# A change to a kernel

A Trainium2 kernel in Tile for eight cores. Each change is traced through the code before it is run; then its result is given, and at the end why.

## The inputs

From the reference program:

~~~python
D_MODEL = 1024
BATCH = 1
SEQ = 1024
DEPTH = 2
CHUNK = 64
SB_BLOCK = 128
EPS = 1e-6
GLA_HEADS = 4
GLA_HEAD_K = 64
GLA_HEAD_V = 128
GLA_DK = GLA_HEADS * GLA_HEAD_K
GLA_DV = GLA_HEADS * GLA_HEAD_V
GLA_GATE_RANK = 16
GLA_GATE_NORMALIZER = 16.0
SB_HEADS = 8
SB_HEAD_DIM = 64
SB_D = SB_HEADS * SB_HEAD_DIM
MIX_WIDTH = GLA_DV + SB_D
IN_WIDTH = 2 * GLA_DK + 2 * GLA_DV + GLA_GATE_RANK + 3 * SB_D
CONV_WIDTH = 31
D_FF = -(-8 * D_MODEL // (3 * 256)) * 256
N_EVEN = (DEPTH + 1) // 2
N_ODD = DEPTH // 2
kernel_name = "hybrid_gla_stickbreaking_conformer_trunk"
_drawn_inputs = setup_float32
def setup_float32(seed: int = 0) -> dict:
    key = jax.random.key(0)
    ks = iter(jax.random.split(key, 32))
    def nrm(shape, scale):
        return jax.random.normal(next(ks), shape, jnp.float32) * scale
    def gain(shape):
        return 1.0 + nrm(shape, 0.05)
    return {
        "x": nrm((BATCH, SEQ, D_MODEL), 1.0),
        "mix_norm": gain((DEPTH, D_MODEL)),
        "ffn_norm": gain((DEPTH, D_MODEL)),
        "hy_w_in": nrm((N_EVEN, D_MODEL, IN_WIDTH), D_MODEL ** -0.5),
        "hy_w_gate2": nrm((N_EVEN, GLA_GATE_RANK, GLA_DK), GLA_GATE_RANK ** -0.5),
        "hy_b_gate": nrm((N_EVEN, GLA_DK), 0.1),
        "hy_gla_norm": gain((N_EVEN, GLA_HEAD_V)),
        "hy_sb_q_norm": gain((N_EVEN, SB_HEAD_DIM)),
        "hy_sb_k_norm": gain((N_EVEN, SB_HEAD_DIM)),
        "hy_w_out": nrm((N_EVEN, MIX_WIDTH, D_MODEL), MIX_WIDTH ** -0.5),
        "cv_w_pw1": nrm((N_ODD, D_MODEL, 2 * D_MODEL), D_MODEL ** -0.5),
        "cv_b_pw1": nrm((N_ODD, 2 * D_MODEL), 0.02),
        "cv_w_dw": nrm((N_ODD, CONV_WIDTH, D_MODEL), CONV_WIDTH ** -0.5),
        "cv_b_dw": nrm((N_ODD, D_MODEL), 0.02),
        "cv_ln_g": gain((N_ODD, D_MODEL)),
        "cv_ln_b": nrm((N_ODD, D_MODEL), 0.02),
        "cv_w_pw2": nrm((N_ODD, D_MODEL, D_MODEL), D_MODEL ** -0.5),
        "cv_b_pw2": nrm((N_ODD, D_MODEL), 0.02),
        "ffn_w_gate": nrm((DEPTH, D_MODEL, D_FF), D_MODEL ** -0.5),
        "ffn_w_up": nrm((DEPTH, D_MODEL, D_FF), D_MODEL ** -0.5),
        "ffn_w_down": nrm((DEPTH, D_FF, D_MODEL), D_FF ** -0.5),
    }
def setup_float32(seed=0):
    import zlib
    import numpy as np
    out = dict(_drawn_inputs(seed))
    spreads = {}
    factors = {'hy_b_gate': 2.747,
     'hy_sb_q_norm': 5.062,
     'hy_sb_k_norm': 5.589,
     'cv_b_pw1': 5.86,
     'cv_b_dw': 3.184,
     'cv_ln_b': 6.247,
     'cv_b_pw2': 3.855,
     'hy_gla_norm': 2.747,
     'cv_ln_g': 2.872}
    for name, (base, spread) in spreads.items():
        noise = np.random.default_rng([zlib.crc32(name.encode()), seed]).standard_normal(out[name].shape)
        drawn = base * np.exp(spread * noise) if base else spread * noise
        out[name] = __import__('jax').numpy.asarray(drawn.astype(out[name].dtype))
    for name, factor in factors.items():
        out[name] = (out[name] * factor).astype(out[name].dtype)
    return out
def setup_inputs():
    return {k: jnp.asarray(v).astype(jnp.bfloat16) for k, v in setup_float32(0).items()}
~~~

## The kernel

This version passes the check below. Parts that the changes do not touch are left out, as marked.

~~~python
from contextlib import ExitStack
import concourse.bass as bass
from concourse import mybir
from concourse.libnrt import Fabric, PhysicalAddress
from concourse.replica_groups import logical_to_physical_core_id
BF = mybir.dt.bfloat16
F16 = mybir.dt.float16
F32 = mybir.dt.float32
ACT = mybir.ActivationFunctionType
ALU = mybir.AluOpType
AX = mybir.AxisListType
ENG = mybir.EngineType
POOL = ENG.Pool
# ... lines 14 to 19 stand in the diff
def core_addr(arm, r):
    node = arm.node_id_4
    base = arm.logical - arm.logical % 8
    phys = logical_to_physical_core_id(base + r, node, trn_type="TRN2")
    pa = PhysicalAddress.from_phys(phys, node_id=node)
    mask = Fabric.Trn2.get_dma_mask(arm.pa.rid, int(arm.pa.se_id), pa.rid, int(pa.se_id))
    return pa, mask
def split_engines(masks, n):
    got = [0] * len(masks)
    free = 0xFFFF
    for i in sorted(range(len(masks)), key=lambda i: bin(masks[i]).count("1")):
        for _ in range(n):
# ... lines 32 to 41 left out
def transfer(pa, mask, dst, src, sem):
    return bass.RemoteDMATransfer(
        dma_engine_mask=mask,
        srcs=[src],
        dsts=[bass.Dst(dst, rid=pa.rid, pnc=pa.pnc, write_sem=sem.sem)],
        alu_op=bass.HOSTGEN_ALU_COPY,
    )
def a2a(tc, dst, src):
    with tc.collective(replica_groups=GROUPS, shared_outs=[dst], sems=1) as cc:
        (recv,) = cc.sems
        for arm in tc.SwitchCoreId([POOL], n=256):
            me = arm.logical % 8
            peers = [core_addr(arm, r) for r in range(8)]
            engines = split_engines([m for _, m in peers], 2)
            cc.remote_dma_fused([transfer(peers[r][0], engines[r], dst[:, me], src[:, r], recv) for r in range(8)])
        cc.wait_inc(recv, 16, acquire=[dst])
def kernel(tc, ins, outs):
    nc = tc.nc
    out = outs[0]
    P = 128
    es = ExitStack()
    with es:
        es.enter_context(tc.manual_schedule(engines={ENG.PE, ENG.Activation, ENG.DVE, ENG.Pool}))
        cst = es.enter_context(tc.tile_pool(name="cst", bufs=1))
        wring = es.enter_context(tc.tile_pool(name="wring", bufs=BUFS))
        pers = es.enter_context(tc.tile_pool(name="pers", bufs=1))
        es_a = ExitStack()
        pa = es_a.enter_context(tc.tile_pool(name="pa", bufs=1))
        pa2 = es_a.enter_context(tc.tile_pool(name="pa2", bufs=2))
        es_p = ExitStack()
        pp = es_p.enter_context(tc.tile_pool(name="pp", bufs=1))
        psA = es_a.enter_context(tc.tile_pool(name="psA", bufs=2, space=bass.MemoryType.PSUM))
        psZ = es_a.enter_context(tc.tile_pool(name="psZ", bufs=3, space=bass.MemoryType.PSUM))
        psO = es_a.enter_context(tc.tile_pool(name="psO", bufs=1, space=bass.MemoryType.PSUM))
        pid = nc.sync.partition_id()
        h64 = (pid // 2) * 64
        c64 = pid * 64
        w_in = ins["hy_w_in"]
# ... lines 80 to 103 stand in the diff
        ones = cst.tile([P, P], BF, name="ones")
        nc.vector.memset(ones[:], 1.0)
        epsc = cst.tile([P, 4], F32, name="epsc")
        nc.vector.memset(epsc[:, 2:3], EPS)
        nc.vector.memset(epsc[:, 3:4], -0.5)
        negtri = pa.tile([P, P], BF, name="negtri")
        nc.vector.memset(negtri[:], -1.0)
        nc.gpsimd.affine_select(out=negtri[:], in_=negtri[:], compare_op=ALU.is_ge, fill=0.0, base=0, pattern=[[-1, P]], channel_multiplier=1)
        negones = pa.tile([P, P], BF, name="negones")
# ... lines 113 to 130 left out
        brow = cst.tile([P, 2, 1024], BF, name="brow")
# ... lines 132 to 137 left out
        gn = cst.tile([P, 3, 1024], BF, name="gn")
        gout = cst.tile([P, 1], BF, name="gout")
        xown = pers.tile([P, 1024], BF, name="xown")
# ... lines 141 to 151 left out
        loads = []
        def ld_wout(j):
            def f(t):
                src = ins["hy_w_out"][0, :, :].rearrange("(g r p) d -> g p r d", g=2, p=64)
# ... lines 156 to 162 left out
        def ld_rows(w, j):
            def f(t):
                nc.sync.dma_start(out=t[:].rearrange("p (k c) -> p k c", k=2), in_=w[j * 256:(j + 1) * 256, :].rearrange("(k p) c -> p k c", p=P))
            return f
        def want(f):
            loads.append(f)
            return len(loads) - 1
        wo_i = [want(ld_wout(j)) for j in range(4)]
        ffn_i = []
        for L in range(2):
            if L == 1:
# ... lines 174 to 201 stand in the diff
        nc.vector.tensor_scalar(out=gmix[:], in0=tpv[:, 0:8], scalar1=32.0, scalar2=None, op0=ALU.mult)
        ss = pa.tile([P, 8], F32, name="ss")
        rstd = pa.tile([P, 8], F32, name="rstd")
        QK = pa.tile([P, 8, 2, 64], F32, name="QK")
        pr = pa.tile([P, 8, 384], BF, name="pr")
        qT = pa.tile([P, 8, P], F16, name="qT")
        kT = pa.tile([P, 8, P], F16, name="kT")
        gqk = pa.tile([P, 64], F32, name="gqk")
        sqj = pp.tile([P, 64], F32, name="sqj")
        rq = pa.tile([P, 16], F32, name="rq")
        xTs = {}
        def xpose(tb):
            tp = psA.tile([P, 1024], BF, name="tp")
            for kb in range(8):
                nc.tensor.transpose(tp[:, kb * P:(kb + 1) * P], x_sb[:, tb, kb * P:(kb + 1) * P], ident[:])
            xT = pp.tile([P, 8, P], BF, name="xT%d" % (tb % 4))
            nc.vector.tensor_tensor(out=xT[:], in0=tp[:].rearrange("p (a b) -> p a b", a=8), in1=gmix[:].unsqueeze(2).to_broadcast([P, 8, P]), op=ALU.mult)
            xTs[tb] = xT
        def stats(tb):
            junk = pp.tile([P, 1024], BF, name="junk")
            nc.scalar.activation(out=junk[:], in_=x_sb[:, tb, :], func=ACT.Square, accum_out=ss[:, tb:tb + 1])
# ... lines 223 to 236 stand in the diff
            nc.gpsimd.tensor_tensor(out=r2[:], in0=r2[:], in1=epsc[:, 3:4].to_broadcast([P, 4]), op=ALU.pow)
            t = HLK[b % 2]
            for i in range(2):
                nc.vector.scalar_tensor_tensor(out=t[:, i, 0, 0:64], in0=QK[:, b * 2 + i, 0, :], scalar=r2[:, 2 * i:2 * i + 1], in1=gqk[:], op0=ALU.mult, op1=ALU.mult)
                nc.vector.tensor_scalar(out=t[:, i, 1, 0:64], in0=QK[:, b * 2 + i, 1, :], scalar1=r2[:, 2 * i + 1:2 * i + 2], scalar2=None, op0=ALU.mult)
        def qkT(b):
            t = HLK[b % 2]
            tq = psA.tile([P, 2, 2, P], F16, name="tp")
            for m in range(2):
                for i in range(2):
                    nc.tensor.transpose(tq[:, m, i, :], t[:, i, m, :], identh[:])
            nc.scalar.copy(qT[:, b * 2:b * 2 + 2, :], tq[:, 0])
            nc.scalar.copy(kT[:, b * 2:b * 2 + 2, :], tq[:, 1])
        SP = []
        for T in range(8):
            SP.append(pa.tile([P, T + 1, P], F16, name="sp%d" % T))
        S4 = {}
        held = {}
# ... lines 255 to 263 left out
        def att1(T, keep=False):
# ... lines 265 to 276 left out
        sbT = pa.tile([64, 8, P], BF, name="sbT")
        ost = {}
        def att2(T):
# ... lines 280 to 296 left out
            return ws
        def att3(T, ws, g, first, last):
            if first:
                ost[g] = psO.tile([P, 4, P], F32, name="o")
            o = ost[g]
            k = 0
            for (lo, n, w) in ws:
                for i in range(n):
# ... lines 305 to 311 stand in the diff
        def gates(h):
            s = slice(4 * h, 4 * h + 4)
# ... lines 314 to 355 stand in the diff
        qkT(3)
        att1(6)
        att1(7, keep=True)
        rev = psA.tile([P, 512], F32, name="pj")
        nc.tensor.matmul(rev[:], lhsT=revm[:], rhs=spg[:].rearrange("p a b -> p (a b)"), start=True, stop=True)
        tot = psA.tile([P, 512], F32, name="pj")
        for tb in range(8):
            nc.tensor.matmul(tot[0:64, tb * 2:tb * 2 + 2], lhsT=spg[:, tb, :], rhs=cind[:], start=True, stop=True)
        vT = cst.tile([P, 32], F32, name="vT")
# ... lines 365 to 367 left out
        pg_ = es_a.enter_context(tc.tile_pool(name="pg", bufs=1))
# ... lines 369 to 383 left out
        for c2 in range(2):
            u = psA.tile([64, 8, 64], F32, name="pj")
            lo = c2 * 64
# ... lines 387 to 389 left out
        Sst = pg_.tile([64, 64, 16], BF, name="Sst")
        nc.vector.tensor_tensor_scan(out=Sst[:].rearrange("p a b -> p (a b)"), data0=decb[:].rearrange("p a b -> p (a b)"), data1=Uv[:].rearrange("p a b c -> p (a b c)"), initial=0.0, op0=ALU.mult, op1=ALU.add)
        a6 = att2(6)
        att3(7, a7, 1, True, False)
        tgq = psA.tile([P, 1024], BF, name="tp")
        for tb in range(8):
            nc.tensor.transpose(tgq[:, tb * P:(tb + 1) * P], grs[:, tb, :], ident[:])
        GT = pg_.tile([P, 1024], BF, name="GT")
# ... lines 398 to 561 stand in the diff
            nc.tensor.matmul(cv[:, q, :], lhsT=ones[:], rhs=brow[:, 0, q * 512:(q + 1) * 512], start=True, stop=False, skip_group_check=True)
        for q in range(2):
            for i in range(4):
                cb = q * 4 + i
                for k in range(31):
                    nc.tensor.matmul(cv[:, q, i * P:(i + 1) * P], lhsT=ut[:, cb, k:k + P], rhs=diag[:, cb, k, :], start=False, stop=(i == 3 and k == 30), skip_group_check=True)
            nc.vector.bn_stats(out=bst[:, q, :], in_=cv[:, q, :])
        mv = pb.tile([P, 2], F32, name="mv")
# ... lines 570 to 622 stand in the diff
~~~

## The check

Each version is built for the chip and then run in the instruction-level simulator with its race detector on. The run must end, and the outputs must be finite and agree with the reference within bounds. A version can fail by a data race, a semaphore race, a deadlock, NaN or inf, wrong values, a read of memory that it has not written, or a refusal by the build. The simulator fills memory that was never written with NaN and refuses most reads of bytes that still belong to an earlier tile. Tile gives a tile its slot at its first write; tiles of one tag take their slots in the order in which the code first writes them, while other ready work may be reordered; a deadlock over slots is found when the kernel is built.

## Change 1, to the kernel above

~~~diff
--- before.py
+++ after.py
@@ -14,6 +14,7 @@
 EPS = 1e-6
 GROUPS = [list(range(8))]
 NF = 11
+NLAST = 4
 BUFS = 19
 def input_shard_spec():
     return {}
@@ -80,24 +81,32 @@
         def wcol(off, n):
             return w_in[0, :, bass.ds(off, n)].rearrange("(kb p) c -> p kb c", p=P)
         x_sb = pp.tile([P, 8, 1024], BF, name="x_sb")
-        for tb in range(4):
-            nc.scalar.dma_start(out=x_sb[:, tb, :], in_=ins["x"][0, tb * P:(tb + 1) * P, :])
-        nc.scalar.preload_act_table_set("softplus")
         mg = pp.tile([8, P], BF, name="mg")
         wglr = pp.tile([P, 8, 16], BF, name="wglr")
         wg2 = pp.tile([16, 64], BF, name="wg2")
         W = pp.tile([P, 8, 512], BF, name="W")
+        rows = pa.tile([P, 3, 64], BF, name="rows")
+        def ld_x(eng, tb):
+            eng.dma_start(out=x_sb[:, tb, :], in_=ins["x"][0, tb * P:(tb + 1) * P, :])
+        def ld_w(c, off):
+            nc.sync.dma_start(out=W[:, :, c:c + 64], in_=wcol(off, 64))
+        ld_x(nc.scalar, 0)
+        ld_x(nc.scalar, 1)
+        nc.scalar.preload_act_table_set("softplus")
+        nc.scalar.dma_start(out=wglr[:], in_=wcol(1536, 16))
+        ld_x(nc.scalar, 2)
+        ld_x(nc.scalar, 3)
         nc.sync.dma_start(out=mg[:], in_=ins["mix_norm"][0, :].rearrange("(a b) -> a b", b=P))
-        nc.sync.dma_start(out=wglr[:], in_=wcol(1536, 16))
+        for c, off in ((0, 1552 + c64), (64, 2064 + c64), (128, h64), (192, 1024 + c64)):
+            ld_w(c, off)
         nc.sync.dma_start(out=wg2[:], in_=ins["hy_w_gate2"][0, :, bass.ds(h64, 64)])
-        for c, off in ((0, 1552 + c64), (64, 2064 + c64), (128, h64), (192, 1024 + c64), (256, 2576 + c64), (320, 256 + h64), (384, 512 + c64)):
-            nc.sync.dma_start(out=W[:, :, c:c + 64], in_=wcol(off, 64))
-        rows = pa.tile([P, 3, 64], BF, name="rows")
+        for c, off in ((256, 2576 + c64), (320, 256 + h64), (384, 512 + c64)):
+            ld_w(c, off)
         nc.sync.dma_start(out=rows[:, 1, :], in_=ins["hy_sb_q_norm"][0, :].partition_broadcast(P))
         nc.sync.dma_start(out=rows[:, 2, :], in_=ins["hy_sb_k_norm"][0, :].partition_broadcast(P))
         nc.sync.dma_start(out=rows[:, 0, :], in_=ins["hy_b_gate"][0, bass.ds(h64, 64)].partition_broadcast(P))
         for tb in range(4, 8):
-            nc.sync.dma_start(out=x_sb[:, tb, :], in_=ins["x"][0, tb * P:(tb + 1) * P, :])
+            ld_x(nc.sync, tb)
         ident = cst.tile([P, P], BF, name="ident")
         nc.vector.memset(ident[:], 1.0)
         nc.gpsimd.affine_select(out=ident[:], in_=ident[:], compare_op=ALU.is_equal, fill=0.0, base=0, pattern=[[-1, P]], channel_multiplier=1)
@@ -174,28 +183,36 @@
                 pw1_i = []
                 for j in range(4):
                     pw1_i.append((want(ld_cols(ins["cv_w_pw1"][0, :, :], j * 256)), want(ld_cols(ins["cv_w_pw1"][0, :, :], 1024 + j * 256))))
+                hold_at = len(loads)
                 pw2_i = [want(ld_rows(ins["cv_w_pw2"][0, :, :], j)) for j in range(4)]
+            last = NLAST if L == 0 else NF
             idx = []
             for j in range(NF):
                 e = [want(ld_cols(ins["ffn_w_gate"][L, :, :], j * 256)), want(ld_cols(ins["ffn_w_up"][L, :, :], j * 256))]
-                if L == 0:
+                if j < NF - last:
                     e.append(want(ld_rows(ins["ffn_w_down"][L, :, :], j)))
                 idx.append(e)
-            if L == 1:
-                for j in range(NF):
-                    idx[j].append(want(ld_rows(ins["ffn_w_down"][L, :, :], j)))
+            for j in range(NF - last, NF):
+                idx[j].append(want(ld_rows(ins["ffn_w_down"][L, :, :], j)))
             ffn_i.append(idx)
         wt = []
-        state = {"used": 0}
+        state = {"used": 0, "cap": hold_at, "first": None}
         def fetch():
-            while len(wt) < len(loads) and len(wt) < state["used"] + BUFS:
+            while len(wt) < min(len(loads), state["cap"], state["used"] + BUFS):
                 t = wring.tile([P, 2048], BF, name="w")
+                if state["first"] is not None:
+                    state["first"](t)
+                    state["first"] = None
                 loads[len(wt)](t)
                 wt.append(t)
         def done(n):
             state["used"] += n
             fetch()
         fetch()
+        def warm(pool, name, n):
+            t = pool.tile([P, 4, P], F32, name=name)
+            for i in range(n):
+                nc.tensor.matmul(t[:, 0, :], lhsT=ident[:], rhs=ones[:], start=True, stop=True)
         tpv = psA.tile([P, 1024], BF, name="tp")
         nc.tensor.transpose(tpv[:, 0:8], mg[:], ident[0:8, 0:8])
         gmix = pa.tile([P, 8], F32, name="gmix")
@@ -223,14 +240,19 @@
         def rstds(lo, hi):
             nc.gpsimd.tensor_scalar(out=rstd[:, lo:hi], in0=ss[:, lo:hi], scalar1=1024 * EPS, scalar2=None, op0=ALU.add)
             nc.gpsimd.tensor_tensor(out=rstd[:, lo:hi], in0=rstd[:, lo:hi], in1=epsc[:, 3:4].to_broadcast([P, hi - lo]), op=ALU.pow)
-        def proj(tb):
-            pj = psA.tile([P, 512], F32, name="pj")
+        pjs = {}
+        def proj(tb, lo, hi, pool=None, name="pj"):
+            if tb not in pjs:
+                pjs[tb] = (pool or psA).tile([P, 4, P], F32, name=name)
+            pj = pjs[tb][:].rearrange("p a b -> p (a b)")
             for kb in range(8):
-                nc.tensor.matmul(pj[:], lhsT=xTs[tb][:, kb, :], rhs=W[:, kb, :], start=(kb == 0), stop=(kb == 7))
-            nc.vector.tensor_scalar(out=QK[:, tb, :, :].rearrange("p a b -> p (a b)"), in0=pj[:, 0:128], scalar1=rstd[:, tb:tb + 1], scalar2=None, op0=ALU.mult)
-            for m in range(2):
-                nc.vector.scalar_tensor_tensor(out=sqj[:], in0=QK[:, tb, m, :], scalar=1.0, in1=QK[:, tb, m, :], op0=ALU.mult, op1=ALU.mult, accum_out=rq[:, 2 * tb + m:2 * tb + m + 1])
-            nc.scalar.activation(out=pr[:, tb, :], in_=pj[:, 128:512], func=ACT.Copy, scale=rstd[:, tb:tb + 1])
+                nc.tensor.matmul(pj[:, lo:hi], lhsT=xTs[tb][:, kb, :], rhs=W[:, kb, lo:hi], start=(kb == 0 and lo == 0), stop=(kb == 7), skip_group_check=True)
+            if lo == 0:
+                nc.vector.tensor_scalar(out=QK[:, tb, :, :].rearrange("p a b -> p (a b)"), in0=pj[:, 0:128], scalar1=rstd[:, tb:tb + 1], scalar2=None, op0=ALU.mult)
+                for m in range(2):
+                    nc.vector.scalar_tensor_tensor(out=sqj[:], in0=QK[:, tb, m, :], scalar=1.0, in1=QK[:, tb, m, :], op0=ALU.mult, op1=ALU.mult, accum_out=rq[:, 2 * tb + m:2 * tb + m + 1])
+            c = max(lo, 128)
+            nc.scalar.activation(out=pr[:, tb, c - 128:hi - 128], in_=pj[:, c:hi], func=ACT.Copy, scale=rstd[:, tb:tb + 1])
         def qknorm(b):
             r2 = pa2.tile([P, 4], F32, name="r2")
             nc.gpsimd.tensor_scalar(out=r2[:], in0=rq[:, 4 * b:4 * b + 4], scalar1=64 * EPS, scalar2=None, op0=ALU.add)
@@ -305,7 +327,7 @@
                     nc.tensor.matmul(o[:, T % 4, :], lhsT=pr[:, lo + i, 128:256], rhs=w[:, i, :], start=(first and k == 0), stop=(last and k == T), skip_group_check=True)
                     k += 1
             if last:
-                nc.vector.tensor_copy(sbT[:, 4 * g:4 * g + 4, :], o[0:64])
+                (nc.vector.tensor_copy if g else nc.scalar.copy)(sbT[:, 4 * g:4 * g + 4, :], o[0:64])
         y = pa.tile([P, 8, 64], F32, name="y")
         spg = pa.tile([P, 8, 64], F16, name="spg")
         sil = pa.tile([P, 8, 64], F32, name="sil")
@@ -314,42 +336,55 @@
             nc.gpsimd.tensor_tensor(out=y[:, s], in0=pr[:, s, 320:384], in1=rows[:, 0:1, :].to_broadcast([P, 4, 64]), op=ALU.add)
             nc.scalar.activation(out=spg[:, s], in_=y[:, s], func=ACT.Softplus, scale=-1.0)
             nc.scalar.activation(out=sil[:, s], in_=pr[:, s, 64:128], func=ACT.Softplus, scale=-1.0)
-        for tb in range(4):
-            stats(tb)
-        rstds(0, 4)
+        stats(0)
+        stats(1)
+        rstds(0, 2)
         xpose(0)
+        xpose(1)
+        stats(2)
+        stats(3)
+        rstds(2, 4)
+        proj(0, 0, 256)
+        xpose(2)
+        proj(1, 0, 256)
+        xpose(3)
+        nc.vector.scalar_tensor_tensor(out=gqk[:], in0=rows[:, 1, :], scalar=8.0, in1=rows[:, 2, :], op0=ALU.mult, op1=ALU.mult)
+        proj(2, 0, 256, psZ, "z")
         tg = psA.tile([P, 1024], BF, name="tp")
         for kb in range(8):
             nc.tensor.transpose(tg[0:16, kb * P:(kb + 1) * P], wglr[:, kb, :], ident[:])
         glT = pp.tile([16, 1024], BF, name="glT")
         nc.vector.tensor_copy(glT[:], tg[0:16, :])
-        xpose(1)
-        pg = psA.tile([P, 512], F32, name="pj")
+        proj(3, 0, 256, psZ, "z")
+        qknorm(0)
+        pg = psO.tile([P, 4, P], F32, name="o")
+        pgv = pg[:].rearrange("p a b -> p (a b)")
         for kb in range(8):
-            nc.tensor.matmul(pg[:, kb * 64:(kb + 1) * 64], lhsT=glT[:, kb * P:(kb + 1) * P], rhs=wg2[:], start=True, stop=True)
-        xpose(2)
-        xpose(3)
-        nc.vector.tensor_copy(W[:, :, 448:512], pg[:].rearrange("p (a b) -> p a b", a=8))
-        for tb in range(8):
-            proj(tb)
-            if tb == 0:
-                nc.vector.scalar_tensor_tensor(out=gqk[:], in0=rows[:, 1, :], scalar=8.0, in1=rows[:, 2, :], op0=ALU.mult, op1=ALU.mult)
-            if tb + 4 < 8:
-                stats(tb + 4)
-                xpose(tb + 4)
+            nc.tensor.matmul(pgv[:, kb * 64:(kb + 1) * 64], lhsT=glT[:, kb * P:(kb + 1) * P], rhs=wg2[:], start=True, stop=True)
+        nc.vector.tensor_copy(W[:, :, 448:512], pgv.rearrange("p (a b) -> p a b", a=8))
+        qknorm(1)
+        for tb in range(4):
+            proj(tb, 256, 512)
+            stats(tb + 4)
+            xpose(tb + 4)
             if tb % 2:
-                qknorm(tb // 2)
-                if tb < 4:
-                    rstds(tb + 3, tb + 5)
-            elif tb >= 2:
-                qkT(tb // 2 - 1)
-            if tb == 3:
-                att1(0)
-                att1(1)
-                gates(0)
-            elif tb == 5:
-                att1(2)
-                att1(3)
+                rstds(tb + 3, tb + 5)
+            if tb == 1:
+                qkT(0)
+            elif tb == 2:
+                qkT(1)
+        att1(0)
+        att1(1)
+        gates(0)
+        proj(4, 0, 512)
+        att1(2)
+        proj(5, 0, 512)
+        qknorm(2)
+        att1(3)
+        proj(6, 0, 512)
+        qkT(2)
+        proj(7, 0, 512)
+        qknorm(3)
         att1(4)
         gates(1)
         att1(5)
@@ -398,164 +433,222 @@
         nc.vector.tensor_copy(GT[:], tgq[:])
         a5 = att2(5)
         att3(6, a6, 1, False, False)
+        a4 = att2(4)
+        att3(5, a5, 1, False, False)
         gl = pg_.tile([P, 8, 2, P], BF, name="gl")
+        ogs, sq16s = [], []
         for hf in range(2):
             og = psA.tile([P, 4, P], F32, name="pj")
             for n in range(8):
                 N = hf * 8 + n
                 nc.tensor.matmul(og[64:128, n // 2, (n % 2) * 64:(n % 2) * 64 + 64], lhsT=Sst[:, :, N], rhs=GT[0:64, N * 64:(N + 1) * 64], start=True, stop=True)
             sl = slice(hf * 4, hf * 4 + 4)
-            sq16 = pg_.tile([P, 4, P], BF, name="sq16")
+            sq16 = pg_.tile([P, 4, P], BF, name="sq16_%d" % hf)
             nc.scalar.activation(out=sq16[64:128, :, :], in_=og[64:128, :, :], func=ACT.Square)
             nc.vector.scalar_tensor_tensor(out=gl[64:128, sl, 0, :], in0=og[64:128, :, :], scalar=gout[64:128, :], in1=GT[64:128, hf * 512:(hf + 1) * 512].rearrange("p (a b) -> p a b", a=4), op0=ALU.mult, op1=ALU.mult)
+            sq16s.append(sq16)
+        a3 = att2(3)
+        att3(4, a4, 1, False, True)
+        for hf in range(2):
             sps = psA.tile([P, 4, P], F32, name="tp")
-            nc.tensor.matmul(sps[64:128, :, :], lhsT=ones[64:128, 0:64], rhs=sq16[64:128, :, :], start=True, stop=True)
-            nc.vector.tensor_copy(gl[64:128, sl, 1, :], sps[64:128, :, :])
+            nc.tensor.matmul(sps[64:128, :, :], lhsT=ones[64:128, 0:64], rhs=sq16s[hf][64:128, :, :], start=True, stop=True)
+            nc.vector.tensor_copy(gl[64:128, hf * 4:hf * 4 + 4, 1, :], sps[64:128, :, :])
         rgl = pg_.tile([P, 8, 2 * P], BF, name="rgl")
         a2a(tc, rgl[64:128], gl[64:128].rearrange("p r a b -> p r (a b)"))
-        a4 = att2(4)
-        att3(5, a5, 1, False, False)
-        prev = (3, att2(3))
-        att3(4, a4, 1, False, True)
+        prev = (3, a3)
         for T in (2, 1, 0):
             cur = (T, att2(T))
             att3(prev[0], prev[1], 0, prev[0] == 3, False)
             prev = cur
         att3(0, prev[1], 0, False, True)
-        rsb = pg_.tile([64, 8, P], BF, name="rsb")
-        a2a(tc, rsb[:], sbT[:])
+        oT = pg_.tile([P, 8, P], BF, name="oT")
+        a2a(tc, oT[0:64], sbT[:])
+        rs = pg_.tile([P, 4, P], F32, name="rs")
+        rgv = rgl[64:128].rearrange("p (h c) (a b) -> p h c a b", c=2, a=2)
+        nc.vector.tensor_tensor(out=rs[64:128], in0=rgv[:, :, 0, 1, :], in1=rgv[:, :, 1, 1, :], op=ALU.add)
+        nc.scalar.activation(out=rs[64:128], in_=rs[64:128], func=ACT.Ln, scale=1.0 / 128, bias=epsc[64:128, 2:3])
+        nc.scalar.activation(out=rs[64:128], in_=rs[64:128], func=ACT.Exp, scale=-0.5)
+        nc.scalar.preload_act_table_set("silu_and_others")
+        for c in range(2):
+            nc.vector.tensor_tensor(out=oT[64:128].rearrange("p (h c) b -> p h c b", c=2)[:, :, c, :], in0=rgv[:, :, c, 0, :], in1=rs[64:128], op=ALU.mult)
+        pws = []
+        for dh in range(2):
+            pw = psA.tile([P, 512], F32, name="pj")
+            nc.tensor.matmul(pw[:], lhsT=ident[:], rhs=xown[:, dh * 512:(dh + 1) * 512], start=True, stop=False)
+            pws.append(pw)
         vps = psA.tile([P, 1024], BF, name="tp")
         nc.tensor.transpose(vps[:, 0:P], vec[:], ident[:])
         for cb in range(8):
             nc.tensor.transpose(vps[:, 128 + cb * 32:160 + cb * 32], dwst[:, cb * P:(cb + 1) * P], ident[0:32, 0:32])
         nc.vector.tensor_copy(vT[:], vps[:, 0:32])
         nc.vector.tensor_copy(wdT[:], vps[:, 128:384].rearrange("p (a b) -> p a b", a=8))
-        oT = pg_.tile([P, 8, P], BF, name="oT")
-        rs = pg_.tile([P, 4, P], F32, name="rs")
-        rgv = rgl[64:128].rearrange("p (h c) (a b) -> p h c a b", c=2, a=2)
-        nc.vector.tensor_tensor(out=rs[64:128], in0=rgv[:, :, 0, 1, :], in1=rgv[:, :, 1, 1, :], op=ALU.add)
-        nc.scalar.activation(out=rs[64:128], in_=rs[64:128], func=ACT.Ln, scale=1.0 / 128, bias=epsc[64:128, 2:3])
-        nc.scalar.activation(out=rs[64:128], in_=rs[64:128], func=ACT.Exp, scale=-0.5)
-        for c in range(2):
-            nc.vector.tensor_tensor(out=oT[64:128].rearrange("p (h c) b -> p h c b", c=2)[:, :, c, :], in0=rgv[:, :, c, 0, :], in1=rs[64:128], op=ALU.mult)
-        nc.vector.tensor_copy(oT[0:64], rsb[:])
-        nc.scalar.preload_act_table_set("silu_and_others")
-        h = pers.tile([P, 1024], F32, name="h")
+        warm(psO, "o", 22)
         for dh in range(2):
-            pw = psA.tile([P, 512], F32, name="pj")
             for R in range(8):
-                nc.tensor.matmul(pw[:], lhsT=oT[:, R, :], rhs=wt[wo_i[R // 2]][:, (R % 2) * 1024 + dh * 512:(R % 2) * 1024 + dh * 512 + 512], start=(R == 0), stop=(R == 7))
-            nc.vector.tensor_tensor(out=h[:, dh * 512:(dh + 1) * 512], in0=pw[:], in1=xown[:, dh * 512:(dh + 1) * 512], op=ALU.add)
+                nc.tensor.matmul(pws[dh][:], lhsT=oT[:, R, :], rhs=wt[wo_i[R // 2]][:, (R % 2) * 1024 + dh * 512:(R % 2) * 1024 + dh * 512 + 512], start=False, stop=(R == 7))
+        h_hi = pers.tile([P, 1024], BF, name="h_hi")
+        h_lo = pers.tile([P, 1024], BF, name="h_lo")
+        hgp = pers.tile([P, 1024], BF, name="hg")
+        hTt = pers.tile([P, 8, P], BF, name="hT")
+        junk2 = pers.tile([P, 512], BF, name="junk2")
+        sh = pers.tile([P, 4], F32, name="sh")
+        dg = pers.tile([P, P], F16, name="dg")
+        Rb = pers.tile([P, P], F32, name="Rb")
+        def half_norm(src, g, q):
+            c = slice(q * 512, (q + 1) * 512)
+            nc.vector.tensor_tensor(out=hgp[:, c], in0=src, in1=gn[:, g, c], op=ALU.mult)
+            nc.scalar.activation(out=junk2[:], in_=src, func=ACT.Square, accum_out=sh[:, q:q + 1])
+        def half_T(q, pool):
+            tp = pool.tile([P, 8, P], BF, name="tp")
+            for i in range(4):
+                nc.tensor.transpose(tp[:, i, :], hgp[:, q * 512 + i * P:q * 512 + (i + 1) * P], ident[:])
+            if q:
+                nc.vector.tensor_copy(hTt[:, 4 * q:4 * q + 4, :], tp[:, 0:4, :])
+            else:
+                nc.scalar.copy(hTt[:, 4 * q:4 * q + 4, :], tp[:, 0:4, :])
+        def rstd_pow():
+            nc.vector.tensor_scalar(out=sh[:, 2:3], in0=sh[:, 0:1], scalar1=sh[:, 1:2], scalar2=1024 * EPS, op0=ALU.add, op1=ALU.add)
+            nc.gpsimd.tensor_tensor(out=sh[:, 3:4], in0=sh[:, 2:3], in1=epsc[:, 3:4], op=ALU.pow)
+            nc.vector.tensor_scalar(out=dg[:], in0=ident[:], scalar1=sh[:, 3:4], scalar2=32.0, op0=ALU.mult, op1=ALU.mult)
+        def rstd_rows():
+            R = psR.tile([P, P], F32, name="R")
+            nc.tensor.matmul(R[:], lhsT=ones[:], rhs=dg[:], start=True, stop=True)
+            nc.vector.tensor_copy(Rb[:], R[:])
+        def split(srcs):
+            for q, s in enumerate(srcs):
+                c = slice(q * 512, (q + 1) * 512)
+                nc.scalar.copy(h_hi[:, c], s)
+            for q, s in enumerate(srcs):
+                c = slice(q * 512, (q + 1) * 512)
+                nc.vector.tensor_tensor(out=h_lo[:, c], in0=s, in1=h_hi[:, c], op=ALU.subtract)
+        def add_h(dst, c):
+            nc.tensor.matmul(dst, lhsT=ident[:], rhs=h_hi[:, c], start=False, stop=False, skip_group_check=True)
+            nc.tensor.matmul(dst, lhsT=ident[:], rhs=h_lo[:, c], start=False, stop=False, skip_group_check=True)
+        def mm_up(ps, wi, ks):
+            for m in range(2):
+                for fb in range(2):
+                    wv = wt[wi[m]][:].rearrange("p (k c) -> p k c", k=8)
+                    for kb in ks:
+                        nc.tensor.matmul(ps[:, m * 2 + fb, :], lhsT=wv[:, kb, fb * P:(fb + 1) * P], rhs=hTt[:, kb, :], start=(kb == 0 and m == 0 and fb == 0), stop=(kb == 7), skip_group_check=True)
+        def scaled(ps):
+            t = pb2.tile([P, 4, P], F32, name="t")
+            nc.vector.tensor_tensor(out=t[:], in0=ps[:], in1=Rb[:].unsqueeze(1).to_broadcast([P, 4, P]), op=ALU.mult)
+            return t
+        def first_chunks(wis, src1, g):
+            pss = [psF.tile([P, 4, P], F32, name="gu") for _ in wis]
+            for ps, wi in zip(pss, wis):
+                mm_up(ps, wi, range(0, 4))
+            half_norm(src1, g, 1)
+            half_T(1, psT)
+            rstd_pow()
+            mm_up(pss[0], wis[0], range(4, 8))
+            rstd_rows()
+            mm_up(pss[1], wis[1], range(4, 8))
+            return pss
+        def glu(ps, a):
+            t = scaled(ps)
+            sg = pb2.tile([P, 2, P], F32, name="sg")
+            nc.scalar.activation(out=sg[:], in_=t[:, 0:2, :], func=ACT.Silu)
+            nc.vector.tensor_tensor(out=a, in0=t[:, 2:4, :], in1=sg[:], op=ALU.mult)
+        half_norm(pws[0][:], 0, 0)
+        half_T(0, psA)
         done(4)
         es_a.close()
         pb = es.enter_context(tc.tile_pool(name="pb", bufs=1))
         pb2 = es.enter_context(tc.tile_pool(name="pb2", bufs=2))
-        psT = es.enter_context(tc.tile_pool(name="psT", bufs=2, space=bass.MemoryType.PSUM))
-        psF = es.enter_context(tc.tile_pool(name="psF", bufs=3, space=bass.MemoryType.PSUM))
-        psD = es.enter_context(tc.tile_pool(name="psD", bufs=1, space=bass.MemoryType.PSUM))
+        psT = es.enter_context(tc.tile_pool(name="psT", bufs=1, space=bass.MemoryType.PSUM))
+        psR = es.enter_context(tc.tile_pool(name="psR", bufs=1, space=bass.MemoryType.PSUM))
+        psF = es.enter_context(tc.tile_pool(name="psF", bufs=2, space=bass.MemoryType.PSUM))
+        psD = es.enter_context(tc.tile_pool(name="psD", bufs=2, space=bass.MemoryType.PSUM))
+        hsrc = [pb.tile([P, 120], BF, name="hsrc%d" % i) for i in range(2)]
+        halo = [pb.tile([P, 120], BF, name="halo%d" % i) for i in range(2)]
+        es_h = ExitStack()
+        cc_h = es_h.enter_context(tc.collective(replica_groups=GROUPS, shared_outs=[t[:] for t in halo], sems=2))
         diag = pb.tile([P, 8, 31, P], BF, name="diag")
         diag_todo = [(cb, k) for cb in range(8) for k in range(31)]
         def build_diags(n):
             for i in range(min(n, len(diag_todo))):
                 cb, k = diag_todo.pop(0)
                 o, s = diag[:, cb, k, :], wdT[:, cb, k:k + 1]
-                if i % 4 == 1:
+                if i % 3 == 1:
                     nc.scalar.activation(out=o, in_=ident[:], func=ACT.Copy, scale=s)
-                elif i % 8 == 3:
+                elif i % 6 == 3:
                     nc.gpsimd.tensor_scalar(out=o, in0=ident[:], scalar1=s, scalar2=None, op0=ALU.mult)
                 else:
                     nc.vector.tensor_scalar(out=o, in0=ident[:], scalar1=s, scalar2=None, op0=ALU.mult)
-        def norm_T(g):
-            sh = pb2.tile([P, 2], F32, name="sh")
-            junk = pb.tile([P, 1024], BF, name="junk2")
-            nc.scalar.activation(out=junk[:, 0:512], in_=h[:, 0:512], func=ACT.Square, accum_out=sh[:, 0:1])
-            nc.vector.scalar_tensor_tensor(out=junk[:, 512:1024], in0=h[:, 512:1024], scalar=1.0, in1=h[:, 512:1024], op0=ALU.mult, op1=ALU.mult, accum_out=sh[:, 1:2])
-            rr = pb2.tile([P, 1], F32, name="rr")
-            nc.vector.tensor_tensor(out=rr[:], in0=sh[:, 0:1], in1=sh[:, 1:2], op=ALU.add)
-            nc.vector.tensor_scalar(out=rr[:], in0=rr[:], scalar1=1.0 / 1024, scalar2=EPS, op0=ALU.mult, op1=ALU.add)
-            nc.gpsimd.tensor_tensor(out=rr[:], in0=rr[:], in1=epsc[:, 3:4], op=ALU.pow)
-            hn = pb2.tile([P, 1024], BF, name="hn")
-            hT = pb2.tile([P, 8, P], BF, name="hT")
-            for q in range(2):
-                c = slice(q * 512, (q + 1) * 512)
-                nc.vector.scalar_tensor_tensor(out=hn[:, c], in0=h[:, c], scalar=rr[:], in1=gn[:, g, c], op0=ALU.mult, op1=ALU.mult)
-                tp = psT.tile([P, 4, P], BF, name="tp2")
-                for i in range(4):
-                    nc.tensor.transpose(tp[:, i, :], hn[:, q * 512 + i * P:q * 512 + (i + 1) * P], ident[:])
-                if q:
-                    nc.vector.tensor_copy(hT[:, 4 * q:4 * q + 4, :], tp[:])
-                else:
-                    nc.scalar.copy(hT[:, 4 * q:4 * q + 4, :], tp[:])
-            return hT
-        def up(hT, L, j, a):
-            ps = psF.tile([P, 4, P], F32, name="gu")
-            for m in range(2):
-                for fb in range(2):
-                    wv = wt[ffn_i[L][j][m]][:].rearrange("p (k c) -> p k c", k=8)
-                    for kb in range(8):
-                        nc.tensor.matmul(ps[:, m * 2 + fb, :], lhsT=wv[:, kb, fb * P:(fb + 1) * P], rhs=hT[:, kb, :], start=(kb == 0), stop=(kb == 7))
-            sg = pb2.tile([P, 2, P], F32, name="sg")
-            nc.scalar.activation(out=sg[:], in_=ps[:, 0:2, :], func=ACT.Silu)
-            nc.vector.tensor_tensor(out=a, in0=ps[:, 2:4, :], in1=sg[:], op=ALU.mult)
-        hT = norm_T(0)
+        aall = pb.tile([P, 2 * NF, P], BF, name="aall")
         dn = psD.tile([P, 2, 512], F32, name="dn")
-        def down(j, a):
-            wv = wt[ffn_i[0][j][2]][:].rearrange("p (k c) -> p k c", k=2)
+        def down(L, dst, j, c, first, last):
+            wv = wt[ffn_i[L][j][2]][:].rearrange("p (k c) -> p k c", k=2)
             for fb in range(2):
+                nc.tensor.matmul(dst, lhsT=aall[:, 2 * j + fb, :], rhs=wv[:, fb, c], start=(first and fb == 0), stop=(last and fb == 1), skip_group_check=True)
+        HALF = [slice(0, 512), slice(512, 1024)]
+        pss = first_chunks(ffn_i[0][0:2], pws[1][:], 0)
+        split([p[:] for p in pws])
+        for j in range(NF):
+            if j < 2:
+                ps = pss[j]
+            else:
+                ps = psF.tile([P, 4, P], F32, name="gu")
+                mm_up(ps, ffn_i[0][j], range(8))
+            glu(ps, aall[:, 2 * j:2 * j + 2, :])
+            if j and j - 1 < NF - NLAST:
                 for dh in range(2):
-                    nc.tensor.matmul(dn[:, dh, :], lhsT=a[:, fb, :], rhs=wv[:, fb, dh * 512:(dh + 1) * 512], start=(j == 0 and fb == 0), stop=(j == NF - 1 and fb == 1))
-        prev = None
-        for j in range(NF):
-            a = pb2.tile([P, 2, P], BF, name="a")
-            up(hT, 0, j, a[:])
-            if j:
-                down(j - 1, prev)
+                    down(0, dn[:, dh, :], j - 1, HALF[dh], j == 1, False)
                 done(3)
-            prev = a
-            build_diags(24)
-        down(NF - 1, prev)
-        done(3)
-        for dh in range(2):
-            c = slice(dh * 512, (dh + 1) * 512)
-            nc.vector.tensor_tensor(out=h[:, c], in0=dn[:, dh, :], in1=h[:, c], op=ALU.add)
+            elif j > NF - NLAST:
+                done(2)
+            if j == 4:
+                for dh in range(2):
+                    add_h(dn[:, dh, :], HALF[dh])
+            build_diags(25)
+        done(2)
+        for j in range(NF - NLAST, NF):
+            down(0, dn[:, 0, :], j, HALF[0], False, j == NF - 1)
+        half_norm(dn[:, 0, :], 1, 0)
+        for j in range(NF - NLAST, NF):
+            if j == NF - 1:
+                half_T(0, psT)
+            down(0, dn[:, 1, :], j, HALF[1], False, j == NF - 1)
+        done(NLAST)
         vpid = nc.vector.partition_id()
         hm8 = pb.tile([P, 8], F32, name="hm8")
         hm = pb.tile([P, 1], F32, name="hm")
+        hb = pb.tile([P, 8], F32, name="hb")
+        ut = pb.tile([P, 8, 158], BF, name="ut")
+        pss = first_chunks(pw1_i[0:2], dn[:, 1, :], 1)
         nc.vector.memset(hm8[:], 1.0)
         nc.vector.memset(hm8[:, 0:1], 0.0)
         nc.vector.tensor_copy(hm[:], hm8[:, bass.ds(vpid, 1)])
-        hb = pb.tile([P, 8], F32, name="hb")
         nc.vector.tensor_scalar(out=hb[:], in0=vT[:, 8:16], scalar1=0.5, scalar2=None, op0=ALU.mult)
-        hT = norm_T(1)
-        ut = pb.tile([P, 8, 158], BF, name="ut")
-        hsrc = [pb.tile([P, 120], BF, name="hsrc%d" % i) for i in range(2)]
-        halo = [pb.tile([P, 120], BF, name="halo%d" % i) for i in range(2)]
-        with tc.collective(replica_groups=GROUPS, shared_outs=[t[:] for t in halo], sems=2) as cc:
-            for j in range(4):
+        for j in range(4):
+            if j < 2:
+                ps = pss[j]
+            else:
                 ps = psF.tile([P, 4, P], F32, name="gu")
-                for m in range(2):
-                    for fb in range(2):
-                        wv = wt[pw1_i[j][m]][:].rearrange("p (k c) -> p k c", k=8)
-                        for kb in range(8):
-                            nc.tensor.matmul(ps[:, m * 2 + fb, :], lhsT=wv[:, kb, fb * P:(fb + 1) * P], rhs=hT[:, kb, :], start=(kb == 0), stop=(kb == 7))
-                done(2)
-                for fb in range(2):
-                    cb = 2 * j + fb
-                    th = pb2.tile([P, P], F32, name="th")
-                    nc.scalar.activation(out=th[:], in_=ps[:, 2 + fb, :], func=ACT.Tanh, scale=0.5, bias=hb[:, cb:cb + 1])
-                    aa = pb2.tile([P, P], F32, name="aa")
-                    nc.vector.tensor_scalar(out=aa[:], in0=ps[:, fb, :], scalar1=vT[:, cb:cb + 1], scalar2=0.5, op0=ALU.add, op1=ALU.mult)
-                    nc.vector.scalar_tensor_tensor(out=ut[:, cb, 30:158], in0=th[:], scalar=1.0, in1=aa[:], op0=ALU.add, op1=ALU.mult)
-                if j % 2:
-                    hf = j // 2
-                    nc.vector.tensor_copy(hsrc[hf][:].rearrange("p (a b) -> p a b", a=4), ut[:, 4 * hf:4 * hf + 4, 128:158])
-                    for arm in tc.SwitchCoreId([POOL], n=256):
-                        pa_, mask = core_addr(arm, (arm.logical % 8 + 1) % 8)
-                        cc.remote_dma_fused([transfer(pa_, split_engines([mask], 8)[0], halo[hf][:], hsrc[hf][:], cc.sems[hf])])
-            for hf in range(2):
-                cc.wait_inc(cc.sems[hf], 8, acquire=[halo[hf][:]])
+                mm_up(ps, pw1_i[j], range(8))
+            t = scaled(ps)
+            for fb in range(2):
+                cb = 2 * j + fb
+                th = pb2.tile([P, P], F32, name="th")
+                nc.scalar.activation(out=th[:], in_=t[:, 2 + fb, :], func=ACT.Tanh, scale=0.5, bias=hb[:, cb:cb + 1])
+                aa = pb2.tile([P, P], F32, name="aa")
+                nc.vector.tensor_scalar(out=aa[:], in0=t[:, fb, :], scalar1=vT[:, cb:cb + 1], scalar2=0.5, op0=ALU.add, op1=ALU.mult)
+                nc.vector.scalar_tensor_tensor(out=ut[:, cb, 30:158], in0=th[:], scalar=1.0, in1=aa[:], op0=ALU.add, op1=ALU.mult)
+            if j % 2:
+                hf = j // 2
+                nc.vector.tensor_copy(hsrc[hf][:].rearrange("p (a b) -> p a b", a=4), ut[:, 4 * hf:4 * hf + 4, 128:158])
+                for arm in tc.SwitchCoreId([POOL], n=256):
+                    pa_, mask = core_addr(arm, (arm.logical % 8 + 1) % 8)
+                    cc_h.remote_dma_fused([transfer(pa_, split_engines([mask], 8)[0], halo[hf][:], hsrc[hf][:], cc_h.sems[hf])])
+                cc_h.wait_inc(cc_h.sems[hf], 8, acquire=[halo[hf][:]])
+        es_h.close()
+        split([dn[:, 0, :], dn[:, 1, :]])
         for hf in range(2):
             nc.vector.tensor_scalar(out=ut[:, 4 * hf:4 * hf + 4, 0:30], in0=halo[hf][:].rearrange("p (a b) -> p a b", a=4), scalar1=hm[:], scalar2=None, op0=ALU.mult)
+        state["cap"] = len(loads)
+        state["first"] = lambda t: nc.vector.tensor_copy(t[0:1, 0:1], halo[1][0:1, 0:1])
+        done(8)
         cv = psD.tile([P, 2, 512], F32, name="dn")
         bst = pb.tile([P, 2, 6], F32, name="bst")
         for q in range(2):
@@ -570,53 +663,75 @@
         nc.vector.bn_aggr(out=mv[:], in_=bst[:])
         rv = pb.tile([P, 1], F32, name="rv")
         nm = pb.tile([P, 1], F32, name="nm")
-        nc.gpsimd.tensor_scalar(out=rv[:], in0=mv[:, 1:2], scalar1=EPS, scalar2=None, op0=ALU.add)
+        nc.vector.tensor_scalar(out=rv[:], in0=mv[:, 1:2], scalar1=EPS, scalar2=None, op0=ALU.add)
         nc.gpsimd.tensor_tensor(out=rv[:], in0=rv[:], in1=epsc[:, 3:4], op=ALU.pow)
         nc.vector.scalar_tensor_tensor(out=nm[:], in0=mv[:, 0:1], scalar=-1.0, in1=rv[:], op0=ALU.mult, op1=ALU.mult)
         yn = pb.tile([P, 1024], BF, name="yn")
         zt = pb.tile([P, 8, P], BF, name="zt")
-        nc.vector.tensor_scalar(out=yn[:, 0:512], in0=cv[:, 0, :], scalar1=rv[:], scalar2=nm[:], op0=ALU.mult, op1=ALU.add)
-        nc.scalar.activation(out=yn[:, 512:1024], in_=cv[:, 1, :], func=ACT.Identity, scale=rv[:], bias=nm[:])
+        pw2 = psD.tile([P, 2, 512], F32, name="dn")
+        for dh in range(2):
+            nc.tensor.matmul(pw2[:, dh, :], lhsT=ones[:], rhs=brow[:, 1, HALF[dh]], start=True, stop=False, skip_group_check=True)
+            add_h(pw2[:, dh, :], HALF[dh])
+        warm(psF, "gu", 16)
+        for q in range(4):
+            c = slice(q * 256, (q + 1) * 256)
+            nc.vector.tensor_scalar(out=yn[:, c], in0=cv[:, q // 2, (q % 2) * 256:(q % 2) * 256 + 256], scalar1=rv[:], scalar2=nm[:], op0=ALU.mult, op1=ALU.add)
+        def mm_pw2(cb, dh):
+            wv = wt[pw2_i[cb // 2]][:].rearrange("p (k c) -> p k c", k=2)
+            nc.tensor.matmul(pw2[:, dh, :], lhsT=zt[:, cb, :], rhs=wv[:, cb % 2, HALF[dh]], start=False, stop=(cb == 7), skip_group_check=True)
         for q in range(2):
-            tp = psT.tile([P, 4, P], BF, name="tp2")
+            tp = psF.tile([P, 4, P], BF, name="gu")
             for i in range(4):
                 cb = q * 4 + i
                 nc.tensor.transpose(tp[:, i, :], yn[:, cb * P:(cb + 1) * P], ident[:])
+            for i in range(4):
+                cb = q * 4 + i
                 nc.scalar.activation(out=zt[:, cb, :], in_=tp[:, i, :], func=ACT.Silu, scale=vT[:, 16 + cb:17 + cb], bias=vT[:, 24 + cb:25 + cb])
-        pw2 = psD.tile([P, 2, 512], F32, name="dn")
-        for dh in range(2):
-            nc.tensor.matmul(pw2[:, dh, :], lhsT=ones[:], rhs=brow[:, 1, dh * 512:(dh + 1) * 512], start=True, stop=False)
-        for dh in range(2):
-            for cb in range(8):
-                wv = wt[pw2_i[cb // 2]][:].rearrange("p (k c) -> p k c", k=2)
-                nc.tensor.matmul(pw2[:, dh, :], lhsT=zt[:, cb, :], rhs=wv[:, cb % 2, dh * 512:(dh + 1) * 512], start=False, stop=(cb == 7))
-            c = slice(dh * 512, (dh + 1) * 512)
-            nc.vector.tensor_tensor(out=h[:, c], in0=pw2[:, dh, :], in1=h[:, c], op=ALU.add)
+        for cb in range(4):
+            for dh in range(2):
+                mm_pw2(cb, dh)
+        for cb in range(4, 8):
+            mm_pw2(cb, 0)
+        half_norm(pw2[:, 0, :], 2, 0)
+        for cb in range(4, 8):
+            if cb == 7:
+                half_T(0, psT)
+            mm_pw2(cb, 1)
         done(4)
-        hT = norm_T(2)
-        aall = pb.tile([P, 2 * NF, P], BF, name="aall")
-        every = [pb.tile([P, 8, 512], BF, name="every%d" % i) for i in range(2)]
-        fin = [pb.tile([P, 512], BF, name="fin%d" % i) for i in range(2)]
+        CUTS = [(0, 512), (512, 256), (768, 256)]
+        every = [pb.tile([P, 8, n], BF, name="every%d" % i) for i, (_, n) in enumerate(CUTS)]
+        fin = [pb.tile([P, n], BF, name="fin%d" % i) for i, (_, n) in enumerate(CUTS)]
+        pss = first_chunks(ffn_i[1][0:2], pw2[:, 1, :], 2)
+        split([pw2[:, 0, :], pw2[:, 1, :]])
         for t in every:
             nc.gpsimd.memset(t[:], 0.0)
+        dn = psD.tile([P, 2, 512], F32, name="dn")
         for j in range(NF):
-            up(hT, 1, j, aall[:, 2 * j:2 * j + 2, :])
-            done(2)
-        with tc.collective(replica_groups=GROUPS, shared_outs=[t[:] for t in every], sems=2, stream="gather") as cc:
-            for dh in range(2):
-                c = slice(dh * 512, (dh + 1) * 512)
-                dn = psD.tile([P, 2, 512], F32, name="dn")
-                for f in range(2 * NF):
-                    wv = wt[ffn_i[1][f // 2][2]][:].rearrange("p (k c) -> p k c", k=2)
-                    nc.tensor.matmul(dn[:, 0, :], lhsT=aall[:, f, :], rhs=wv[:, f % 2, c], start=(f == 0), stop=(f == 2 * NF - 1))
-                nc.vector.tensor_tensor(out=fin[dh][:], in0=dn[:, 0, :], in1=h[:, c], op=ALU.add)
+            if j < 2:
+                ps = pss[j]
+            else:
+                ps = psF.tile([P, 4, P], F32, name="gu")
+                mm_up(ps, ffn_i[1][j], range(8))
+            glu(ps, aall[:, 2 * j:2 * j + 2, :])
+            if j:
+                done(2)
+        done(2)
+        with tc.collective(replica_groups=GROUPS, shared_outs=[t[:] for t in every], sems=3, stream="gather") as cc:
+            for i, (lo, n) in enumerate(CUTS):
+                d = psF.tile([P, 4, P], F32, name="gu") if i else dn
+                d = d[:].rearrange("p a b -> p (a b)")[:, 0:n]
+                c = slice(lo, lo + n)
+                for j in range(NF):
+                    down(1, d, j, c, j == 0, j == NF - 1)
+                    if j == 0:
+                        add_h(d, c)
+                nc.vector.tensor_copy(fin[i][:], d)
                 for arm in tc.SwitchCoreId([POOL], n=256):
                     pa_, mask = core_addr(arm, 0)
-                    cc.remote_dma_fused([transfer(pa_, split_engines([mask], 8)[0], every[dh][:, arm.logical % 8], fin[dh][:], cc.sems[dh])])
+                    cc.remote_dma_fused([transfer(pa_, split_engines([mask], 8)[0], every[i][:, arm.logical % 8], fin[i][:], cc.sems[i])])
                     if arm.logical % 8 == 0:
-                        cc.wait_inc(cc.sems[dh], 64, acquire=[every[dh][:]])
-        for dh in range(2):
-            c = slice(dh * 512, (dh + 1) * 512)
+                        cc.wait_inc(cc.sems[i], 64, acquire=[every[i][:]])
+        for i, (lo, n) in enumerate(CUTS):
             for q in range(2):
                 eng = nc.sync if q else nc.scalar
-                eng.dma_start(out=out[0, q * 512:(q + 1) * 512, c].rearrange("(r p) c -> p r c", p=P), in_=every[dh][:, 4 * q:4 * q + 4, :])
+                eng.dma_start(out=out[0, q * 512:(q + 1) * 512, lo:lo + n].rearrange("(r p) c -> p r c", p=P), in_=every[i][:, 4 * q:4 * q + 4, :])
~~~

### Trace

1. The hunks, in order:
   - `NLAST = 4` is added. The x and W loads are re-queued, and `rows` is allocated earlier.
   - Weight list: L0 down tiles 7..10 go last, and `hold_at`, `cap` and `first` are added. `warm` is new.
   - `proj` is split by columns and may use psZ "z". `att3` copies group 0 on ScalarE, and the prologue is reordered.
   - Tail of phase A: `sq16_0/1`, `a2a` straight into `oT[0:64]`, and `pws` seeded with `xown`.
   - Residual as `h_hi/h_lo`, norm as half_norm/half_T/rstd_rows, and new PSUM pools psT 1, psR 1, psF 2, psD 2 double banks.
   - FFN0, pw1 with an early collective, conv, pw2, FFN1, and an output in three cuts.

2. Weight list indices.
   - wo takes 0..3. L0 takes seven triples (4..24), four pairs (25..32) and four downs (33..36).
   - pw1 takes 37..44, so `hold_at` = 45. pw2 takes 45..48, L1 pairs 49..70 and L1 downs 71..81. Total 82.
   - `hold_at` is bound in the L == 1 branch, before `state` reads it.

3. Does the ring starve?
   - The first `fetch()` gives 19 tiles. `done(4)` gives 23.
   - j=1..7 call `done(3)`, so used reaches 25. At j=7 the down tile read is 24, fetched long before.
   - j=8..10 call `done(2)`, giving 31, then 33, then `done(NLAST)` gives 37. The limit is 56, capped at 45, and pw1 needs up to 44.
   - After the cap lifts, `done(8)` gives used 45 and fetches to 64. pw2 ends at used 49.
   - L1 j=10 reads 69 and 70 with used 67. The final `done(2)` gives 71, while all 82 were fetched.
   - No `done` counts a tile still to be read: 25 covers 0..24, and 27 comes only after j=8's pairs.

4. `state["first"]` writes one element of tile 45 from `halo[1]`, which the collective has filled and `wait_inc` acquired. The load then overwrites the whole tile, a tracked write-after-write. Its old slot belonged to a released tile.

5. Split projection.
   - `start=(kb == 0 and lo == 0)`: the low half clears the bank's bits. The high half has no start, so its kb=0 finds clear bits and overwrites, and kb=1..7 add. That is the shared-bank idiom of the Trainium skill's PSUM page.
   - Tiles 0 and 1 hold both "pj" slots. Tiles 2 and 3 hold two of three "z" slots, and `pg` uses "o". All are finished before `proj(4, ...)` and `att1(0)`.
   - Columns: lo=0, hi=256 writes `pr` 0:128; lo=256 writes 128:384; 0..512 writes all. W 448:512 is copied before any high half.

6. Order of statistics and norms.
   - `rstds(0,2)` and `rstds(2,4)` follow their stats. tb=1 gives 4..5 and tb=3 gives 6..7.
   - `gqk` is written before `qknorm(0)`. `HLK[0]` is read by `qkT(0)` before `qknorm(2)` rewrites it.
   - `att1(4)` and `att1(5)` follow `qkT(2)`. `xT0` is rewritten only after `proj(0,256,512)`. Nothing is read early.

7. Attention tail. The bodies of att1 and att2 are left out; their relative order is kept. Both `sq16` tiles have separate names. `oT[0:64]` comes from the exchange and 64:128 from VectorE, so both halves exist before the `lhsT=oT[:, R, :]` reads.

8. PSUM count. Phase A is 4+3+1 = 8 banks. Phase B is 1+1+2+4 = 8.

9. Can `pws` survive `es_a.close()`?
   - `first_chunks(..., pws[1][:], 0)` and `split([p[:] for p in pws])` read psA tiles after the pool closes.
   - TensorE writes two "gu" tiles first. The VectorE subtract in `split` sits behind the hT copy, which needs transposes queued behind those "gu" writes.
   - If "gu", "tp" or "R" had to take a `pws` bank, this would be a cycle.
   - Releases depend on all accessors and slots are taken at first write. With z, o and tp free, six banks remain for tp, R and two gu. `dn` is first written at j=1, after `split`.
   - Thus a placement exists. How the builder lays out a reopened pool is not on the page, so this stays the main risk.

10. SBUF after the switch. Removed: h 4096, junk2 2048, hn 4096, hT 4096, a 1024, which is 15360 bytes. Added: four 2048 tiles, junk2 1024, dg 256, Rb 512, t 4096 and sh 16, which is 14096 before padding. `every` stays 16384 and `fin` 2048. The larger phase does not grow materially. The phase A total cannot be formed.

11. Norm algebra. `sh[:,3]` is (sum + 1024·EPS)^-0.5. `dg` is diagonal with 32 times that. `ones.T @ dg` puts token t's factor in column t on every partition, matching `ps` as feature × token. The tensor_tensor in `scaled` has one PSUM input. GpSimd touches only SBUF, `sh` and `epsc`. F16 `dg` holds values of moderate size.

12. `mm_up` starts only at kb=0, m=0, fb=0. The other three 128-column groups find clear bits, and kb 4..7 accumulate later with nothing else in the bank.

13. Residual.
    - `dn` starts at down(0) per bank, and `add_h` at j=4 uses h0. The second `split` comes after that and before pw2's `add_h`. The third comes after pw2 has ended and before FFN1's `add_h`.
    - psD slots alternate: dn, cv, pw2 (after split of dn), dn again (after cv is read by yn). No cycle appears.
    - Half 0 is read while TensorE writes half 1, which is another bank. ScalarE and VectorE both read `src` in one bank; same-bank pairs on two engines are serialised.

14. Halo. `cc_h` opens early. Each core sends hf 0 before waiting for 8, from one sender on 8 engines, and hf 1 has its own semaphore. No cross-core cycle follows, since sends precede waits.

15. Conv and output.
    - `build_diags(25)` eleven times is 275 against 248. The yn slices 0..3 cover 1024 columns. Both 4-transpose groups use "gu" slots.
    - CUTS cover 512+256+256. "gu" flattened to 0:256 stays in one bank. `sems=3` matches, and 8 senders × 8 = 64. Each `every` is zeroed before the collective.

16. Weighing. No count, start flag or semaphore total fails. The riskiest access is the read of `pws` after `es_a.close()`. It is covered by release on last access and by free banks for the new tiles, not by a printed line of the kernel. If it fails, it would most likely be a slot deadlock at build. The forecast is a pass with that reservation.

Verdict before the run: it passes the check (chance of passing: 66 in 100).

### Result

The version deadlocked.

~~~text
concourse.bass_interp.DeadlockException: Deadlock detected!
Tile w_1716 (needed by I-1717, InstDMACopy from kernel.py::170) is waiting for a slot of tag 'w' (without tag= or offset=, a tile's tag is its name) of pool 'wring' (bufs=19); all of that tag's slots are held by w_1552, w_1554, w_1556, w_1558, w_217, w_219, w_221, w_223, w_225, w_227, w_229, w_231, w_233, w_235, w_237, w_239, w_241, w_243, w_245.
If the tiles on a line above must be live at the same time, raise bufs= for their tag or give some of them another tag.
Core 0, ins I-1563, BassTilePoolBoundary (release boundary of pool psA) from kernel.py::556 deadlocked waiting for instruction I-1675, InstTensorTensor from kernel.py::523 to complete in instruction I-1563
Core 0, ins I-1563, BassTilePoolBoundary (release boundary of pool psA) from kernel.py::556 deadlocked waiting for instruction I-1676, InstTensorTensor from kernel.py::523 to complete in instruction I-1563
Core 0, ins I-1572, BassTilePoolBoundary (alloc boundary of pool psT) from kernel.py::559 deadlocked waiting for instruction I-1563, BassTilePoolBoundary (release boundary of pool psA) from kernel.py::556 to complete in instruction I-1572
Core 0, ins I-1575, BassTilePoolBoundary (alloc boundary of pool psR) from kernel.py::560 deadlocked waiting for instruction I-1563, BassTilePoolBoundary (release boundary of pool psA) from kernel.py::556 to complete in instruction I-1575
Core 0, ins I-1578, BassTilePoolBoundary (alloc boundary of pool psF) from kernel.py::561 deadlocked waiting for instruction I-1563, BassTilePoolBoundary (release boundary of pool psA) from kernel.py::556 to complete in instruction I-1578
Core 0, ins I-1595, InstMatmult from kernel.py::532 deadlocked waiting for instruction I-1578, BassTilePoolBoundary (alloc boundary of pool psF) from kernel.py::561 to complete in instruction I-1595
[cut]
~~~

## Trying a fix

Step 9 saw the risk but counted free banks; the wait is on the whole pool. I-1563, the release boundary of psA, waits for I-1675 and I-1676, the two `h_lo` subtracts that `split` makes from `pws` after `es_a.close()`. I-1578, the alloc boundary of psF, waits for I-1563, and matmul I-1595 of `mm_up` waits for I-1578. The subtracts follow the copy of `half_T(1, psT)` on VectorE, whose transposes follow that matmul on TensorE and need psT, held too by I-1572. The `w_1716` line is a consequence: its load needs a weight slot that the stalled matmuls keep. Every read of `pws` must therefore come before the close. Hoisting `half_norm` out of `first_chunks` leaves each engine's order alone at the two `psD` calls, where no pool closes.

~~~diff
--- before.py
+++ after.py
@@ -535,9 +535,8 @@
             nc.vector.tensor_tensor(out=t[:], in0=ps[:], in1=Rb[:].unsqueeze(1).to_broadcast([P, 4, P]), op=ALU.mult)
             return t
-        def first_chunks(wis, src1, g):
+        def first_chunks(wis):
             pss = [psF.tile([P, 4, P], F32, name="gu") for _ in wis]
             for ps, wi in zip(pss, wis):
                 mm_up(ps, wi, range(0, 4))
-            half_norm(src1, g, 1)
             half_T(1, psT)
             rstd_pow()
@@ -553,4 +552,6 @@
         half_norm(pws[0][:], 0, 0)
         half_T(0, psA)
+        half_norm(pws[1][:], 0, 1)
+        split([p[:] for p in pws])
         done(4)
         es_a.close()
@@ -584,6 +585,5 @@
                 nc.tensor.matmul(dst, lhsT=aall[:, 2 * j + fb, :], rhs=wv[:, fb, c], start=(first and fb == 0), stop=(last and fb == 1), skip_group_check=True)
         HALF = [slice(0, 512), slice(512, 1024)]
-        pss = first_chunks(ffn_i[0][0:2], pws[1][:], 0)
-        split([p[:] for p in pws])
+        pss = first_chunks(ffn_i[0][0:2])
         for j in range(NF):
             if j < 2:
@@ -617,5 +617,6 @@
         hb = pb.tile([P, 8], F32, name="hb")
         ut = pb.tile([P, 8, 158], BF, name="ut")
-        pss = first_chunks(pw1_i[0:2], dn[:, 1, :], 1)
+        half_norm(dn[:, 1, :], 1, 1)
+        pss = first_chunks(pw1_i[0:2])
         nc.vector.memset(hm8[:], 1.0)
         nc.vector.memset(hm8[:, 0:1], 0.0)
@@ -702,5 +703,6 @@
         every = [pb.tile([P, 8, n], BF, name="every%d" % i) for i, (_, n) in enumerate(CUTS)]
         fin = [pb.tile([P, n], BF, name="fin%d" % i) for i, (_, n) in enumerate(CUTS)]
-        pss = first_chunks(ffn_i[1][0:2], pw2[:, 1, :], 2)
+        half_norm(pw2[:, 1, :], 2, 1)
+        pss = first_chunks(ffn_i[1][0:2])
         split([pw2[:, 0, :], pw2[:, 1, :]])
         for t in every:
~~~

All reads of `pws` now stand before `es_a.close()` and depend only on earlier work, so the psA boundary can complete before `mm_up` writes a "gu" tile. Their targets `hgp`, `junk2`, `sh`, `h_hi` and `h_lo` lie in `pers`, so no space total changes. The remaining risk is a fault that the deadlock hid, most likely in the early-opened halo collective or the held weight loads; the counts there agree. Chance of passing: 80 in 100.

The patched version passed the check.

The patch cures the fault: with the reads of `pws` ahead of the close, the check passes; the patched version was not run on a chip. "Every read of `pws` must therefore come before the close" is too strong. A later read is harmless if no work that it waits for needs a pool laid over psA. The opening order of the phase B pools is therefore another place where a mend may lie. Given up is the overlap of the first FFN0 `mm_up` halves with the second half's norm and with `split`.

## Why change 1 failed

The deciding rule comes from the message: a boundary belongs to a whole pool, so one late reader of psA holds back each new pool laid over it, idle slots included. Queue order then closes the cycle, since by data alone the subtracts do not need the `hTt` copy. Before the change the kernel added `pw` into `h` before `es_a.close()`, and no psA read was left for later.

On a chip. The build stops while the instructions are being ordered, so no program exists and nothing reaches a chip.

The trace in hindsight. Step 9 posed the right question and closed it wrongly: "With z, o and tp free, six banks remain for tp, R and two gu". It assumed that the new tiles could use any free bank, tile by tile. By the message the new pools wait at a boundary for the whole of psA.

The printed order of opening was enough to suspect this. psT, psR and psF fill four banks before psD, as many as psA filled before psZ and psO. Step 8 had the counts 4+3+1 and 1+1+2+4 but did not lay one row over the other. That the banks are handed out in opening order is inferred, but the message fits it.

Step 9 also described the queue cycle, and step 16 named a slot deadlock at build as the likeliest failure. Step 16 then repeated the false closing: "covered by release on last access and by free banks for the new tiles". The patched version passes with the ring counts of step 3 unchanged.

To carry over. When a tile is read after its PSUM pool closes, lay the old and new pools over the banks in opening order.
